# A change to a kernel

A Trainium2 kernel in Tile. Each change is traced through the code before it is run; then its result is given, and at the end why.

## The inputs

From the reference program:

~~~python
D_MODEL = 1024
BATCH = 1
SEQ = 512
DEPTH = 2
NORM_EPS = 1e-6
D_FF = 256 * ((8 * D_MODEL // 3 + 255) // 256)
CHUNK = 64
MIX_W = D_MODEL
M_DH = 64
M_W = MIX_W // 4
M_HEADS = M_W // M_DH
R_DH = 64
R_W = MIX_W // 4
R_HEADS = R_W // R_DH
ROPE_BASE = 10000.0
G_DH = 128
G_W = MIX_W - M_W - R_W
G_HEADS = G_W // G_DH
CONV_K = 4
IN_SIZES = (M_W, M_W, M_W, M_W, M_HEADS, M_HEADS,
            R_W, R_W, R_W, R_W,
            G_W, G_W, G_W, G_W, G_HEADS, G_HEADS)
IN_W = sum(IN_SIZES)
DEPTH_2 = 1
SSM_EXPAND = 2
SSM_D_INNER = SSM_EXPAND * D_MODEL
SSM_HEAD_DIM = 64
SSM_HEADS = SSM_D_INNER // SSM_HEAD_DIM
SSM_GROUPS = 4
SSM_HEADS_PER_GROUP = SSM_HEADS // SSM_GROUPS
SSM_D_STATE = 128
SSM_CONV = 4
SSM_CHUNK = 128
SSM_BC_DIM = SSM_GROUPS * SSM_D_STATE
SSM_CONV_DIM = SSM_D_INNER + 2 * SSM_BC_DIM
SSM_NORM_GROUP = SSM_D_INNER // SSM_GROUPS
SSM_DT_MIN = 0.001
SSM_DT_MAX = 0.1
LRU_WIDTH = 1280
LRU_BLOCKS = 10
LRU_BLOCK = LRU_WIDTH // LRU_BLOCKS
def setup_inputs(seed=0):
    out = dict(first_inputs(seed))
    for name, value in second_inputs(seed + 1).items():
        if name != "x":
            out[name + "_2"] = value
    return out
def setup_inputs(seed=0):
    import zlib
    import numpy as np
    out = dict(_drawn_inputs(seed))
    spreads = {}
    factors = {'m_i_bias': 64.0,
     'm_out_norm': 6.273,
     'r_out_norm': 5.619,
     'g_out_norm': 4.0,
     'ffn2_norm': 4.186,
     'ssm_conv_b_2': 3.849,
     'lru_b_r_2': 57.633,
     'lru_b_i_2': 33.076}
    for name, (base, spread) in spreads.items():
        noise = np.random.default_rng([zlib.crc32(name.encode()), seed]).standard_normal(out[name].shape)
        drawn = base * np.exp(spread * noise) if base else spread * noise
        out[name] = __import__('jax').numpy.asarray(drawn.astype(out[name].dtype))
    for name, factor in factors.items():
        out[name] = (out[name] * factor).astype(out[name].dtype)
    return out
~~~

## The kernel

This version passes the check below. Parts that the changes do not touch are left out, as marked.

~~~python
from contextlib import ExitStack
import numpy as np
import concourse.bass as bass
import concourse.tile as tile
from concourse import mybir
from concourse._compat import with_exitstack
F32 = mybir.dt.float32
F32R = mybir.dt.float32r
AF = mybir.ActivationFunctionType
ALU = mybir.AluOpType
AX = mybir.AxisListType
PE = mybir.EngineType.PE
# ... lines 13 to 15 left out
P = 128
S = 512
NT = S // P
DM = 1024
KB = DM // P
DFF = 2816
FB = DFF // P
DEPTH = 2
# ... lines 24 to 29 stand in the diff
RATE = 0.8
PACE = [0.8, 1.1, 1.0, 0.7]
LPACE = 0.8
LRU = [range(0, 4), range(4, 7), range(7, 10)]
LRU_STARTS = [0, 2, 5]
MH, MD = 4, 64
GH = 4
SH, SP_, SG, SN = 32, 64, 4, 128
# ... lines 38 to 46 left out
def column_layout():
# ... lines 48 to 52 left out
    for l in range(DEPTH):
        add(f"ffn1_{l}", KB)
        add(f"mix_{l}", KB)
        add(f"ffn2_{l}", KB)
        add(f"conv_{l}", 12 * 4)
        add(f"onorm_{l}", KB)
        add(f"rbias_{l}", 1)
    add("norm1", KB)
    add("norm2", KB)
    add("normf", KB)
    add("final", KB)
# ... lines 64 to 78 left out
    add("done", 1)
    return cols, n
COLS, NCOL = column_layout()
CONSTS = ["ident", "ones", "zmask", "causal", "blocks", "m16", "m32", "m64", "perm"]
TABLES = ["cos", "sin", "ret0", "ret1", "ret2", "ret3", "scan1", "scan2"]
def constants():
    p = np.arange(P)[:, None]
    n = np.arange(P)[None, :]
    out = {"ident": (p == n), "ones": np.ones((P, P)), "zmask": np.where(p <= n, 0.0, -BIG), "causal": p <= n}
    for s in (16, 32, 64):
        out[f"m{s}"] = ((p // s) % 2 == 1) & (n // s == p // s - 1)
    out["blocks"] = p // BS == n // BS
    half = MD // 2
    perm = np.zeros((P, P))
    for m in range(P):
        if m % MD < half:
            perm[m + half, m] = -1.0
        else:
            perm[m - half, m] = 1.0
    out["perm"] = perm
    consts = np.stack([np.asarray(out[c], np.float32) for c in CONSTS], axis=1)
    f32 = np.float32
    inv = f32(10000.0) ** (-np.arange(0, MD, 2, dtype=f32) / f32(MD))
    ang = (np.arange(S, dtype=f32)[None, :] * inv[np.arange(P) % half][:, None]).astype(np.float64)
    tabs = {"cos": np.cos(ang), "sin": np.sin(ang)}
    pos = np.arange(S)[None, :] - np.arange(P)[:, None]
    for h in range(MH):
        lg = np.float64(np.log1p(-f32(2.0) ** f32(-5 - h)).astype(f32))
        tabs[f"ret{h}"] = np.where(pos >= 0, np.exp(np.maximum(pos, 0) * lg) * MD ** -0.5, 0.0)
    chunk = (np.arange(S) % P != 0).astype(f32)
    sc = np.zeros((P, S))
    sc[ROW_F:ROW_F + 4] = 1.0
    sc[ROW_G:ROW_G + 4] = chunk
    tabs["scan1"] = sc
    sc = np.zeros((P, S))
    sc[SH:2 * SH] = chunk
    tabs["scan2"] = sc
# ... lines 116 to 134 stand in the diff
        self.cols = self.const.tile([P, NCOL], F32, name="cols")
        nc.sync.dma_start(self.cols, a["cols"])
        self.ealog = self.const.tile([P, DEPTH + 1], F32, name="ealog")
        nc.scalar.activation(self.ealog, self.cols[:, COLS["alog"]:COLS["alog"] + DEPTH + 1], AF.Exp)
        self.h = []
        for k in range(KB):
# ... lines 141 to 148 stand in the diff
        return self.cst[:, CONSTS.index(name), :]
    def cb(self, name, n=NT):
        return self.c(name).unsqueeze(1).to_broadcast([P, n, P])
    def col(self, name, i=0, rows=slice(0, P)):
        j = COLS[name] + i
        return self.cols[rows, j:j + 1]
    def slot(self, name, dt=F32, shape=(P, S)):
        return self.slots.tile(list(shape), dt, name=name, tag="s")
    def mini(self, name, n, tag=None, bufs=4):
        return self.tiny.tile([P, n], F32, name=name, tag=tag or f"t{n}", bufs=bufs)
# ... lines 159 to 176 stand in the diff
        assert o + n <= UNIT
# ... lines 178 to 187 stand in the diff
            wh, wl = self.weight(key + (k,))
            st, en = first and j == 0, last and j == len(xs) - 1
            nc.tensor.matmul(ps, lhsT=wh, rhs=xh, start=st, stop=False)
            nc.tensor.matmul(ps, lhsT=wh, rhs=xl, start=False, stop=False)
            nc.tensor.matmul(ps, lhsT=wl, rhs=xh, start=False, stop=en)
    def mm3_abreast(self, outs, xs):
        for j, x in enumerate(xs):
            for ps, key in outs:
                self.mm3(ps, key, [x], first=j == 0, last=j == len(xs) - 1)
    def split(self, src, name):
        hi, lo = self.slot(name + "h", F32R), self.slot(name + "l", F32R)
        self.nc.scalar.activation(hi, src, AF.Copy)
        self.nc.vector.tensor_tensor(lo, src, hi.bitcast(F32), ALU.subtract)
        return hi, lo
    def rsqrt(self, dst, src, scale, tmp, eps=EPS):
        nc = self.nc
        v, t, r = tmp("rv"), tmp("rt"), tmp("rr")
        nc.vector.tensor_scalar(v, src, scale, eps, ALU.mult, ALU.add)
        with self.tc.manual_schedule(engines={ACT}):
            nc.scalar.activation(t, v, AF.Ln)
            nc.scalar.activation(r, t, AF.Exp, scale=-0.5)
        nc.vector.tensor_tensor(t, r, r, ALU.mult)
        nc.vector.scalar_tensor_tensor(t, v, -0.5, t, ALU.mult, ALU.mult)
        nc.vector.scalar_tensor_tensor(dst, t, 1.5, r, ALU.add, ALU.mult)
    def rsqrt_small(self, dst, src, scale, eps, tmp):
        nc = self.nc
        v, t = tmp("rv"), tmp("rt")
        one = dst.shape[-1] == 1
        nc.vector.tensor_scalar(v, src, scale, eps, ALU.mult, ALU.add)
# ... lines 217 to 229 left out
    def silu2(self, x):
        t = self.slot("th")
        self.nc.scalar.activation(t, x, AF.Tanh, scale=0.5)
        self.nc.vector.scalar_tensor_tensor(x, t, 1.0, x, ALU.add, ALU.mult)
    def scaled(self, k, gain):
        nc = self.nc
        h, g = self.h[k], self.col(gain, k)
        hi, lo = self.slot("xh", F32R), self.slot("xl", F32R)
        nc.scalar.activation(hi, h, AF.Copy, scale=g)
        nc.vector.scalar_tensor_tensor(lo, h, g, hi.bitcast(F32), ALU.mult, ALU.subtract)
        return k, hi, lo
    def squares(self, k, acc):
        nc = self.nc
        sq = self.slot("sq")
        nc.scalar.activation(sq, self.h[k], AF.Square)
        if acc is None:
            return sq
        new = self.slot("sqa")
        nc.gpsimd.tensor_tensor(new, acc, sq, ALU.add)
        return new
    def total(self, *terms):
        ps = self.ps("nps", tag="mx")
        for i, t in enumerate(terms):
            self.nc.tensor.matmul(ps, lhsT=self.c("ones"), rhs=t, start=i == 0, stop=i == len(terms) - 1)
        return ps
    def root_tok(self, row, scale=1.0 / DM, eps=EPS):
# ... lines 256 to 259 left out
        nc.vector.tensor_reduce(t, v3(d), AX.X, ALU.add)
        rt = self.mini("rtc", NT, tag="rtc", bufs=2)
        self.rsqrt_small(rt, t, scale, eps, lambda n: self.mini(n, NT))
        return rt
    def norm(self, gain):
        xs, acc = [], None
        for k in range(KB):
            xs.append(self.scaled(k, gain))
            acc = self.squares(k, acc)
        r, ps = self.slot("R"), self.total(acc)
        self.rsqrt(r, ps, 1.0 / DM, self.slot)
        return xs, r, ps
    def norm_of_norm(self, gain1, gain2):
        nc = self.nc
        xs, acc1, acc2 = [], None, None
        for k in range(KB):
            acc1 = self.squares(k, acc1)
            nc.scalar.activation(self.h[k], self.h[k], AF.Copy, scale=self.col(gain1, k))
            xs.append(self.scaled(k, gain2))
            acc2 = self.squares(k, acc2)
        r, v = self.slot("R"), self.slot("v2")
        ps1, ps2 = self.total(acc1), self.total(acc2)
        nc.vector.tensor_scalar(v, ps1, EPS / DM, EPS * EPS, ALU.mult, ALU.add)
        nc.vector.scalar_tensor_tensor(v, ps2, 1.0 / DM, v, ALU.mult, ALU.add)
        self.rsqrt(r, v, 1.0, self.slot, eps=0.0)
        return xs, r, v, ps1
    def first_root(self, m):
        nc = self.nc
        r = self.slot("R1")
        self.rsqrt(r, m.ps1, 1.0 / DM, self.slot)
        yield
        for k in range(KB):
            nc.gpsimd.tensor_tensor(self.h[k], self.h[k], r, ALU.mult)
    def by_token(self, m, *args):
# ... lines 294 to 329 stand in the diff
        return ps
    def tok_step(self, out, key, xs, j):
        nc = self.nc
        k, xh, xl = xs[j]
        wh, wl = self.weight(key + (k,), 4)
        for t in range(NT):
            sl = slice(t * P, (t + 1) * P)
            nc.tensor.matmul(out[t], lhsT=xh[:, sl], rhs=wh, start=j == 0, stop=False)
            nc.tensor.matmul(out[t], lhsT=xl[:, sl], rhs=wh, start=False, stop=False)
            nc.tensor.matmul(out[t], lhsT=xh[:, sl], rhs=wl, start=False, stop=j == len(xs) - 1)
    def transpose4(self, src, name):
        ps = self.ps(name, (P, NT, P), tag="mx")
        for t in range(NT):
            self.nc.tensor.transpose(ps[:, t], src[:, t * P:(t + 1) * P], self.c("ident"))
        return ps
    def softplus(self, t, tmp):
# ... lines 346 to 348 left out
        nc.scalar.activation(e, e, AF.Exp, scale=-1.0)
        nc.vector.tensor_scalar(w, e, 1.0, None, ALU.add)
        yield
        with self.tc.manual_schedule(engines={ACT}):
            nc.scalar.activation(l, w, AF.Ln)
            nc.vector.scalar_tensor_tensor(w, w, 1.0, e, ALU.subtract, ALU.subtract)
            nc.scalar.activation(e, l, AF.Exp, scale=-1.0)
        yield
        nc.vector.tensor_tensor(w, w, e, ALU.mult)
        nc.vector.tensor_tensor(l, l, w, ALU.subtract)
# ... lines 359 to 361 left out
    def conv(self, ps, r, wname, wi, bias=None):
        nc = self.nc
        x = self.slot("cpad", shape=(P, S + 4))
        nc.gpsimd.memset(x[:, 0:4], 0.0)
        nc.vector.tensor_tensor(x[:, 4:], ps, r, ALU.mult)
        acc = self.slot("cacc")
        w = lambda j: self.col(wname, wi * 4 + j)
        if bias is None:
            nc.scalar.activation(acc, x[:, 4:], AF.Copy, scale=w(3))
        else:
            nc.scalar.activation(acc, x[:, 4:], AF.Identity, scale=w(3), bias=bias)
        for j in (2, 1, 0):
            nc.vector.scalar_tensor_tensor(acc, x[:, 1 + j:1 + j + S], w(j), acc, ALU.mult, ALU.add)
        return acc
# ... lines 376 to 379 left out
    def finish(self, psT, gain, gate, out, j):
        y = self.slot("yf")
        self.nc.vector.scalar_tensor_tensor(y, psT, gain, gate, ALU.mult, ALU.mult)
        out.append((j,) + self.split(y, "y"))
    def fill(self, n=1):
        self.due += n * self.pace
        n = int(self.due)
        self.due -= n
# ... lines 388 to 394 left out
    def drain(self, gen=None):
        while self.queue and (gen is None or any(g is gen for g in self.queue)):
            self.advance(1)
    def lockstep(self, gens, starts=None, fills=None):
        gens = list(zip(starts or [0] * len(gens), gens))
        i = 0
        while gens:
# ... lines 402 to 408 stand in the diff
        ps = self.proj(("small", l), xs)
        self.lockstep([self.rows1(m, ps), self.by_token(m, total), self.values(m)])
        self.queue = [self.retention(m), self.mlstm(m)]
# ... lines 412 to 417 stand in the diff
        for b in blocks[:wave]:
            pds[b] = self.ps("pd")
            self.mm3(pds[b], key + (b,), y[:-late], last=False)
        for b in blocks:
            first = b not in pds
            if first:
                pds[b] = self.ps("pd")
            self.mm3(pds[b], key + (b,), y if first else y[-late:], first=first)
            yield b, pds[b]
    def rows1(self, m, ps):
# ... lines 428 to 430 left out
        nc.vector.tensor_scalar(t, t, self.col(f"rbias_{l}"), self.col("rsign"), ALU.add, ALU.mult)
# ... lines 432 to 434 left out
        nc.vector.tensor_scalar(mul, self.ealog[:, l:l + 1], self.col("rneg_g"), self.col("rneg"), ALU.mult, ALU.add)
# ... lines 436 to 441 left out
        m.drow = self.dram.tile([P, S], F32, name="drow", tag="drow")
        nc.sync.dma_start(m.drow, rows)
        yield
        tok = self.slot("rowT", shape=(P, NT, P))
        nc.vector.tensor_copy(tok, self.transpose4(rows, "rowT"))
        tcol = lambda row, n=4: tok[:, :, row:row + n]
        tiny = lambda name: self.tiny.tile([P, NT, 4], F32, name=name, tag=name, bufs=2)
# ... lines 449 to 453 left out
        nc.vector.tensor_tensor(m.aj, tcol(ROW_I), tcol(ROW_F), ALU.subtract)
# ... lines 455 to 459 left out
    def gate(self, m, key):
        ps = self.proj(key, m.xs)
        g = self.slot("gate")
# ... lines 463 to 465 left out
    def delta(self, m, h):
# ... lines 467 to 472 left out
            ps = self.ps(name, (P, NT, P), tag="mx")
# ... lines 474 to 520 left out
        nc.vector.tensor_tensor(v3(d), v3(aT), self.cb("blocks"), ALU.mult)
# ... lines 522 to 525 left out
        A, X, t = sq3(ax[:, 0:BS * BS]), sq3(ax[:, BS * BS:2 * BS * BS]), sq3(tmp[:, 0:BS * BS])
# ... lines 527 to 539 left out
        for j in range(BS - 1):
            n, w = BS - 1 - j, j + 1
            col, row = A[:, j, w:].unsqueeze(2), X[:, j, 0:w].unsqueeze(1)
# ... lines 543 to 557 left out
        for s in (16, 32, 64):
# ... lines 559 to 569 left out
            if s == 16:
                gate = self.gate(m, ("gz", l, h))
# ... lines 572 to 576 left out
        for c in range(NT):
            with self.tc.manual_schedule(engines={PE}):
                pu = self.ps("pu", (P, P), tag="mx")
# ... lines 580 to 636 left out
        ps = self.ps("pv", (d, S), tag="mx")
# ... lines 638 to 641 left out
        ps = self.ps("pvt", (P, NT, d), tag="mx")
# ... lines 643 to 648 left out
        ps = self.transpose4(yt, "yT")
# ... lines 650 to 656 left out
        m.V = []
        for t, ps in enumerate(out):
# ... lines 659 to 664 left out
    def mlstm(self, m):
# ... lines 666 to 668 left out
        for h in range(MH):
            b, half = divmod(h, 2)
# ... lines 671 to 680 left out
            A = fb
# ... lines 682 to 705 left out
            num = self.weighted(w, [v[:, h * (MD + 1):(h + 1) * (MD + 1)] for v in m.V], MD + 1)
# ... lines 707 to 711 left out
            nc.vector.tensor_tensor(v3(yt)[:, :, half * MD:(half + 1) * MD], num[:, :, 0:MD], s.unsqueeze(2).to_broadcast([P, NT, MD]), ALU.mult)
            yield
            if half:
                ps = self.proj(("mo", l, b), m.xs)
                gate = self.slot("gate")
                nc.vector.tensor_tensor(gate, ps, r, ALU.mult)
                nc.scalar.activation(gate, gate, AF.Tanh, scale=0.5)
                nc.gpsimd.tensor_scalar(gate, gate, 1.0, 0.5, ALU.add, ALU.mult)
                self.by_pair(m, yt, b, b, gate)
                yield
    def retention(self, m):
# ... lines 723 to 725 left out
        for b in range(2):
            for name in ("rk", "rq"):
# ... lines 728 to 731 left out
                pr = self.ps("rot", tag="mx")
# ... lines 733 to 743 left out
            for half in range(2):
                h = 2 * b + half
# ... lines 746 to 750 left out
                w = self.scores(k[half], q, fn)
                yield
                v0 = MH * (MD + 1) + h * MD
                num = self.weighted(w, [v[:, v0:v0 + MD] for v in m.V], MD)
                s = self.norm_scale(num, NT, MD, half=True)
                nc.vector.tensor_tensor(v3(yt)[:, :, half * MD:(half + 1) * MD], num, s.unsqueeze(2).to_broadcast([P, NT, MD]), ALU.mult)
                yield
# ... lines 758 to 764 stand in the diff
        m.gb = self.tiny.tile([P, 16], F32, name="gb", tag="gb", bufs=1)
        nc.vector.tensor_scalar(m.gb, self.cols[:, COLS["gbias"]:COLS["gbias"] + 16], 0.5, None, ALU.mult)
        ps = self.proj(("dt",), xs)
        groups = [self.ssd_group(m, g) for g in range(SG)]
        for d in groups:
            d.z = self.ssd_z(m, d)
        self.lockstep([self.rows2(m, ps), self.by_token(m, v, 1.0, 0.0), groups[0].z])
        gates, decay = self.gates(m, 1), self.lru_decay(m)
        self.queue = [self.first_root(m), decay, gates]
        for _ in self.ssd_proj(m, groups[0]):
            self.fill(1)
        self.drain(decay)
        self.advance(2)
        self.lockstep([self.ssd_prep(m, groups[0], 0)])
        for g, d in enumerate(groups):
            nxt = groups[g + 1] if g + 1 < SG else None
            last = self.ssd_proj(m, nxt) if nxt else self.lru_proj(m, range(4))
            self.queue = [last] + ([nxt.z] if nxt else [])
            if g:
                self.queue.append(self.ssd_out(m, groups[g - 1]))
            self.queue.append(gates)
            self.pace, self.due = PACE[g], 0.0
            end = self.ssd(m, d, nxt, last)
        def finish():
            yield from end
            self.queue += [self.ssd_out(m, groups[-1]), self.gates(m, 0)]
        self.drain(last)
        yl = []
        self.pace = LPACE
        self.lockstep([finish()] + [self.lru(m, b, yl) for b in LRU], [2] + LRU_STARTS)
        self.pace = 1.0
        self.drain()
        mix = []
        for j, ps in self.out_proj(("w_out_lru",), yl, range(KB)):
            t = self.slot("mixt")
            nc.vector.scalar_tensor_tensor(t, m.gl[j], 1.0, ps, ALU.add, ALU.mult)
# ... lines 801 to 806 stand in the diff
    def rows2(self, m, ps):
        nc = self.nc
        t = self.slot("rowt")
        nc.vector.tensor_tensor(t, ps, m.r, ALU.mult)
        nc.vector.tensor_scalar(t, t, self.col("dtb"), None, ALU.add)
# ... lines 812 to 814 left out
        nc.vector.tensor_scalar(mul, self.ealog[:, DEPTH:], self.col("dneg"), self.col("done"), ALU.mult, ALU.add)
# ... lines 816 to 820 left out
        m.drow = self.dram.tile([P, S], F32, name="drow", tag="drow")
        nc.sync.dma_start(m.drow, rows)
        yield
        m.tok = tok = self.slot("rowT", shape=(P, NT, P))
# ... lines 825 to 829 left out
    def ssd_group(self, m, g):
        d = type("Group", (), dict(g=g, x={}, z=None, zt=[], st=None, y=None, chunk={}))
        return d
    def ssd_proj(self, m, d):
        g = d.g
        for name, key, i in [("B", ("B", g), 16 + g), ("C", ("C", g), 20 + g)] + [(b, ("xs", 4 * g + b), 4 * g + b) for b in range(4)]:
            ps = self.proj(key, m.xs)
            d.x[name] = self.conv(ps, m.r, "sconv", i, bias=self.col("sconvb", i))
            self.silu2(d.x[name])
            yield
    def ssd_z(self, m, d):
        out = [self.ps("pt") for _ in range(NT)]
        for kk in range(KB):
# ... lines 843 to 845 left out
        for t, ps in enumerate(out):
            a = self.slot("z")
            self.nc.scalar.activation(a, ps, AF.Tanh, scale=m.rth[:, t:t + 1])
            self.nc.gpsimd.tensor_scalar(a, a, 1.0, m.rth[:, t:t + 1], ALU.add, ALU.mult)
            self.nc.vector.tensor_tensor(a, ps, a, ALU.mult)
            d.zt.append(a)
    def ssd_out(self, m, d):
        nc = self.nc
        for j in range(KB):
            ps = self.ps("pd")
            self.mm3(ps, ("w_out_ssm", j), d.y)
            if m.acc[j] is None:
                m.acc[j] = self.slot("acc")
                nc.vector.tensor_copy(m.acc[j], ps)
# ... lines 860 to 863 left out
    def ssd_prep(self, m, d, c):
        nc, g = self.nc, d.g
        R = SH // SG
# ... lines 867 to 885 left out
        nc.scalar.activation(v3(xt), px, AF.Copy, scale=0.5)
# ... lines 887 to 893 left out
        if c < NT - 1:
# ... lines 895 to 898 left out
            xe = self.slot("xe")
# ... lines 900 to 920 left out
    def ssd_main(self, m, d, c):
        nc, g = self.nc, d.g
        R = SH // SG
# ... lines 924 to 934 left out
        pd = self.ps("pdg", tag="mx")
# ... lines 936 to 944 left out
        nc.scalar.activation(sq, xt, AF.Copy, scale=s)
        yield
        yield
        py = self.transpose4(sq, "pyT")
# ... lines 949 to 953 left out
        for b in range(4):
            _, yh, yl = d.y[b]
            nc.scalar.activation(yh[:, sl], yf[:, b * P:(b + 1) * P], AF.Copy)
            nc.vector.tensor_tensor(yl[:, sl], yf[:, b * P:(b + 1) * P], yh[:, sl].bitcast(F32), ALU.subtract)
    def ssd(self, m, d, nxt, last):
# ... lines 959 to 969 left out
        if nxt:
            self.drain(last)
            self.lockstep([self.ssd_prep(m, nxt, 0), main[-1]])
            self.drain(nxt.z)
# ... lines 974 to 1007 left out
    def lru(self, m, blocks, out):
# ... lines 1009 to 1014 left out
        for b in blocks:
# ... lines 1016 to 1028 left out
            nc.scalar.activation(th, rg, AF.Tanh, scale=m.hc[:, b:b + 1], bias=m.hc[:, b:b + 1])
            nc.gpsimd.tensor_scalar(th, th, 1e-37, 2.0, ALU.max, ALU.min)
            nc.scalar.activation(rg, rg, AF.Exp, scale=m.cc[:, b:b + 1], bias=m.cc[:, b:b + 1])
            gts[b] = rg, ig, th
            yield
        with self.tc.manual_schedule(engines={ACT}):
            for b in blocks:
                nc.scalar.activation(gts[b][2], gts[b][2], AF.Ln)
            for b in blocks:
                nc.scalar.activation(gts[b][2], gts[b][2], AF.Exp, scale=0.5, bias=m.lq)
        yield
        for b in blocks:
# ... lines 1041 to 1051 left out
            nc.scalar.activation(w, w, AF.Tanh, scale=float(np.sqrt(2.0 / np.pi)))
            nc.vector.scalar_tensor_tensor(w, w, 1.0, t, ALU.add, ALU.mult)
            nc.vector.tensor_tensor(hs, hs, w, ALU.mult)
            out.append((b,) + self.split(hs, "yl"))
            yield
    def final(self, gain):
        nc = self.nc
        acc = None
        for k in range(KB - 1):
            acc = self.squares(k, acc)
        terms = [acc, self.squares(KB - 1, None)]
        tot = self.ps("tot", (P, NT), tag="mx")
        for t in range(NT):
            for i, sq in enumerate(terms):
                nc.tensor.matmul(tot[:, t:t + 1], lhsT=sq[:, t * P:(t + 1) * P], rhs=self.c("ones")[:, 0:1], start=i == 0, stop=i == 1)
        rt = self.mini("rtc", NT, tag="rtc", bufs=2)
        self.rsqrt_small(rt, tot, 1.0 / DM, EPS, lambda n: self.mini(n, NT))
        for k in range(KB):
            nc.scalar.activation(self.h[k], self.h[k], AF.Copy, scale=self.col(gain, k))
        for i in range(2):
            for t in range(NT):
                ps = self.ps("hT", (P, 4, P), tag=("mm", "mx")[i])
                for k in range(4):
                    nc.tensor.transpose(ps[:, k], self.h[4 * i + k][:, t * P:(t + 1) * P], self.c("ident"))
                y = self.slot("y")
                v = y.rearrange("p (k n) -> p k n", k=4)
                if t % 2:
                    nc.scalar.activation(v, ps, AF.Copy, scale=rt[:, t:t + 1])
                else:
# ... lines 1081 to 1112 stand in the diff
    if n == "small":
        _, l, k = key
        t = np.zeros((P, P), np.float32)
        for row, name in ((ROW_I, "mi"), (ROW_F, "mf"), (ROW_G, "ga"), (ROW_B, "gb")):
            t[:, row:row + 4] = block(i["w_in"][l], k, OFF[name], 4)
        return t
    if n == "mvrv":
        _, l, k, j = key
        return block(i["w_in"][l], k, OFF["mv" if j < 2 else "rv"] + (j % 2) * P)
    if n in OFF:
        _, l, m, k = key
        return block(i["w_in"][l], k, OFF[n] + m * P)
    if n == "dt":
        t = np.zeros((P, P), np.float32)
        t[:, 0:SH] = t[:, SH:2 * SH] = block(i["w_in_2"][0], key[1], OFF2["dt"], SH)
        return t
    if n == "z":
        _, g, k, j = key
        return block(i["w_in_2"][0], k, OFF2["z"] + (4 * g + j) * P)
    if n in OFF2:
        _, m, k = key
        return block(i["w_in_2"][0], k, OFF2[n] + m * P)
    if n in ("lwr", "lwi"):
        return i["lru_w_r_2" if n == "lwr" else "lru_w_i_2"][0][key[1]]
    if n in ("w_out_ssm", "w_out_lru", "w_out2"):
        _, m, k = key
        return block(i[{"w_out_ssm": "w_out_ssm_2", "w_out_lru": "w_out_lru_2", "w_out2": "w_out_2"}[n]][0], k, m * P)
    _, l, m, k = key
    if n == "down2":
        return block(i["w_ffn_out_2"][0], k, m * P)
    return block(i["w_ffn_in_2"][0], k, (m if n == "gate2" else FB + m) * P)
def pack_columns(i):
    c = np.zeros((P, NCOL), np.float32)
    def put(name, v):
        v = np.asarray(v, np.float32)
        c[:, COLS[name]:COLS[name] + v.shape[0]] = v.T
    def rows(name, at, v, j=0):
        c[at:at + len(v), COLS[name] + j] = v
    blk = lambda v: np.asarray(v).reshape(-1, P)
    taps = lambda w: np.asarray(w).reshape(4, -1, P).transpose(1, 0, 2).reshape(-1, P)
    for l in range(DEPTH):
        put(f"ffn1_{l}", blk(i["ffn1_norm"][l]))
        put(f"mix_{l}", blk(i["mix_norm"][l]))
        put(f"ffn2_{l}", blk(i["ffn2_norm"][l]))
        put(f"conv_{l}", taps(i["g_conv"][l]))
        put(f"onorm_{l}", np.concatenate([blk(i[n][l]) for n in ("m_out_norm", "r_out_norm", "g_out_norm")]))
# ... lines 1159 to 1162 left out
    put("final", blk(i["final_norm"]))
    put("norm1", blk(i["norm1_w_2"][0]))
    put("norm2", blk(i["norm2_w_2"][0]))
    put("normf", blk(i["norm_f_w_2"]))
# ... lines 1167 to 1178 left out
    one = np.ones(4, np.float32)
    c[:, COLS["rsign"]] = 1.0
    rows("rsign", ROW_F, -one)
    rows("rsign", ROW_B, -one)
    rows("rneg", ROW_F, -one)
    rows("rneg", ROW_B, -one)
    rows("rneg_g", ROW_G, -one)
# ... lines 1186 to 1201 stand in the diff
        "dskip": np.repeat(i["ssm_d_2"][0], SP_).reshape(SG, -1).copy(),
    }
    nc = bacc.Bacc("TRN2", target_bir_lowering=False, num_devices=1)
# ... lines 1205 to 1214 stand in the diff
~~~

## The check

Each version is built for the chip and then run in the instruction-level simulator with its race detector on. The run must end, and the outputs must be finite and agree with the reference within bounds. A version can fail by a data race, a semaphore race, a deadlock, NaN or inf, wrong values, a read of memory that it has not written, or a refusal by the build. The simulator fills memory that was never written with NaN and refuses most reads of bytes that still belong to an earlier tile. Tile gives a tile its slot at its first write; tiles of one tag take their slots in the order in which the code first writes them, while other ready work may be reordered; a deadlock over slots is found when the kernel is built. The race detector takes semaphore waits and drains, with what follows from them, as order. Queue order serves between TensorE's matmuls and transposes, except in the row-tile case below; on another engine it does not order a compute instruction's write after an earlier compute instruction's read, whatever the distance. It also counts as data races, when nothing orders them, two engines on one PSUM bank and 32-partition quadrant, reads included; two matmuls from different row tiles of one tiling mode into one bank and quadrant; and two Pool instructions in which different Q7 cores both read or both write the same 16 partitions, the cores being counted from each operand's start partition. A wait on an engine's compute instruction covers its earlier compute instructions. Most reads of SBUF or PSUM bytes last written under another tensor's name are refused, padding included.

## Change 1, to the kernel above

~~~diff
--- before.py
+++ after.py
@@ -24,6 +24,13 @@
 EPS = 1e-6
 BIG = 1e30
 UNIT = 8
+SLOTS = 63
+WBUFS = 12
+HT = S // 2
+ENDS = (3, 7)
+LEAD = 8
+MIX1, MIX2 = 328, 912
+FFNS = [(tuple(f"ffn{i}_w_{w}" for w in ("gate", "up", "down")), l) for l in range(2) for i in (1, 2)] + [(("gate2", "up2", "down2"), 0)]
 BS = 16
 NB = P // BS
 STARTS = [0, 6, 10, 14]
@@ -116,19 +123,19 @@
     tables = np.stack([np.asarray(tabs[t], f32) for t in TABLES])
     return np.ascontiguousarray(consts), np.ascontiguousarray(tables)
 class Builder:
-    def __init__(self, ctx, tc, a, out, parts=None):
+    def __init__(self, ctx, tc, a, out):
         self.tc, self.nc, self.a, self.out = tc, tc.nc, a, out
         self.keys = []
         self.units = {}
-        self.n_units = a["ws"].shape[0]
-        self.parts = parts
+        self.quads, self.stage, self.first = [], 0, None
+        self.planned = self.bound = 0
         nc = self.nc
         pool = lambda n, b, **k: ctx.enter_context(tc.tile_pool(name=n, bufs=b, **k))
         self.const = pool("const", 1)
         self.hpool = pool("h", 1)
-        self.wpool = pool("w", 2)
+        self.wpool = pool("w", WBUFS)
         self.queue, self.pace, self.due = [], 1.0, 0.0
-        self.slots = pool("slots", 71)
+        self.slots = pool("slots", SLOTS)
         self.tiny = pool("tiny", 4)
         self.psum = pool("psum", 1, space=bass.MemoryType.PSUM)
         self.dram = pool("dram", 2, space=bass.MemoryType.DRAM)
@@ -141,8 +148,8 @@
             t = self.hpool.tile([P, S], F32, name=f"h{k}")
             nc.sync.dma_start(t, a["xT"][:, k])
             self.h.append(t)
-            if k in (0, 2, 4):
-                self.load_unit(k // 2)
+            if k == 1:
+                self.ahead()
         self.cst = self.const.tile([P, len(CONSTS), P], F32, name="cst")
         nc.sync.dma_start(self.cst, a["consts"])
     def c(self, name):
@@ -159,18 +166,25 @@
     def ps(self, name, shape=(P, S), tag="mm"):
         bufs = 4
         return self.psum.tile(list(shape), F32, name=name, tag=tag, bufs=bufs)
+    def wtile(self, name, dt=F32):
+        return self.wpool.tile([P, UNIT * P], dt, name=name, tag="w")
+    def parts_of(self, src):
+        hi, lo = self.wtile("whi", F32R), self.wtile("wlo", F32R)
+        self.nc.scalar.activation(hi, src, AF.Copy)
+        self.nc.vector.tensor_tensor(lo, src, hi.bitcast(F32), ALU.subtract)
+        return hi, lo
     def load_unit(self, u):
-        if u in self.units or u >= self.n_units:
+        if u in self.units or u >= self.bound:
             return
-        nc = self.nc
-        raw = self.wpool.tile([P, UNIT * P], F32, name="wraw", tag="wraw", bufs=2)
-        nc.sync.dma_start(raw, self.a["ws"][u])
-        hi = self.wpool.tile([P, UNIT, P], F32R, name="whi", tag="whi", bufs=3)
-        lo = self.wpool.tile([P, UNIT, P], F32R, name="wlo", tag="wlo", bufs=3)
-        f = lambda t: t.rearrange("p a b -> p (a b)")
-        nc.scalar.activation(f(hi), raw, AF.Copy)
-        nc.vector.tensor_tensor(f(lo), raw, f(hi).bitcast(F32), ALU.subtract)
-        self.units[u] = (hi, lo)
+        raw = self.wtile("wraw")
+        self.nc.sync.dma_start(raw, self.a["ws"][u])
+        self.units[u] = self.parts_of(raw)
+    def stream(self, tiles):
+        self.planned += tiles
+        self.bound = -(-self.planned // UNIT)
+    def begin(self, tiles):
+        self.stream(tiles)
+        self.load_unit(self.planned // UNIT - tiles // UNIT)
     def weight(self, key, n=1):
         i = len(self.keys)
         u, o = divmod(i, UNIT)
@@ -178,10 +192,10 @@
         self.load_unit(u)
         self.load_unit(u + 1)
         hi, lo = self.units[u]
+        self.units = {i: t for i, t in self.units.items() if i >= u}
         for j in range(n):
             self.keys.append(key + (j,) if n > 1 else key)
-        f = lambda t: t[:, o:o + n].rearrange("p a b -> p (a b)")
-        return f(hi), f(lo)
+        return hi[:, o * P:(o + n) * P], lo[:, o * P:(o + n) * P]
     def mm3(self, ps, key, xs, first=True, last=True):
         nc = self.nc
         for j, (k, xh, xl) in enumerate(xs):
@@ -294,36 +308,174 @@
         m.rt, m.rth = self.root_tok(*args), self.mini("rth", NT, tag="rth", bufs=2)
         self.nc.vector.tensor_scalar(m.rth, m.rt, 0.5, None, ALU.mult)
         yield
-    def ffn(self, gain, names, l, factor):
-        nc = self.nc
-        xs, r, _ = self.norm(gain)
-        half = FB // 2
-        for f0 in (0, half):
-            hid = []
-            ahead = {}
-            if f0 == 0:
-                for f in range(2):
-                    ahead[f] = self.ps("pg"), self.ps("pu", tag="mx")
-                self.mm3_abreast([(ahead[f][i], (names[i], l, f)) for f in range(2) for i in range(2)], xs)
-            for f in range(f0, f0 + half):
-                if f in ahead:
-                    pg, pu = ahead[f]
-                else:
-                    pg, pu = self.ps("pg"), self.ps("pu", tag="mx")
-                    self.mm3(pg, (names[0], l, f), xs)
-                    self.mm3(pu, (names[1], l, f), xs)
-                g, u = self.slot("g"), self.slot("u")
-                nc.vector.tensor_tensor(g, pg, r, ALU.mult)
-                nc.vector.tensor_tensor(u, pu, r, ALU.mult)
-                s = self.slot("sg")
-                nc.scalar.activation(s, g, AF.Silu)
-                y = self.slot("hid")
-                nc.vector.tensor_tensor(y, s, u, ALU.mult)
-                hid.append((f,) + self.split(y, "hid"))
-            for m in range(KB):
-                pd = self.ps("pd", tag=("mm", "mx")[m % 2])
-                self.mm3(pd, (names[2], l, m), hid)
-                nc.vector.scalar_tensor_tensor(self.h[m], pd, factor, self.h[m], ALU.mult, ALU.add)
+    def load_quad(self, key):
+        nc, q = self.nc, len(self.quads)
+        self.quads.append(key)
+        src = self.a["wq"][q]
+        w = type("Quad", (), dict(sums=self.wtile("wsum"), a11=self.slot("wa"), rest=self.wtile("wrest"), part={}))
+        nc.sync.dma_start(w.sums, src[:, 0:1024])
+        nc.sync.dma_start(w.a11, src[:, 0:512])
+        nc.sync.dma_start(w.rest, src[:, 1024:2048])
+        nc.gpsimd.dma_start(w.sums, src[:, 512:1536], accum_op=ALU.add)
+        return w
+    def prepare(self, w, p):
+        nc = self.nc
+        if p in w.part:
+            return
+        lo, hi = slice(0, 512), slice(512, 1024)
+        if p == "a":
+            w.part["a"] = self.split(w.a11, "wa")
+        elif p in "ce":
+            t = self.parts_of(w.sums)
+            w.part["e"], w.part["c"] = [x[:, lo] for x in t], [x[:, hi] for x in t]
+        elif p == "b":
+            w.part["b"] = self.split(w.rest[:, hi], "wb")
+        elif p == "d":
+            w.s2 = self.slot("ws")
+            nc.gpsimd.tensor_tensor(w.s2, w.sums[:, lo], w.rest[:, lo], ALU.add)
+            w.part["d"] = self.split(w.s2, "wd")
+        else:
+            self.prepare(w, "b")
+            self.prepare(w, "d")
+            nc.vector.tensor_tensor(w.rest[:, hi], w.rest[:, hi], w.s2, ALU.add)
+            t = self.parts_of(w.rest)
+            w.part["g"], w.part["f"] = [x[:, lo] for x in t], [x[:, hi] for x in t]
+    def split_to(self, out, src):
+        hi, lo = out
+        self.nc.scalar.activation(hi, src, AF.Copy)
+        self.nc.vector.tensor_tensor(lo, src, hi.bitcast(F32), ALU.subtract)
+    def halves(self, gain):
+        nc = self.nc
+        lo, hi = slice(0, HT), slice(HT, S)
+        xs, acc = [], None
+        for i in range(KB // 2):
+            x = {}
+            if i % 2 == 0:
+                b11 = self.slot("bh", F32R), self.slot("bl", F32R)
+            xe, xo, n, t = (self.slot(v) for v in ("xe", "xo", "n", "t"))
+            nn, tt, bb = ((self.slot(v + "h", F32R), self.slot(v + "l", F32R)) for v in ("n", "t", "b"))
+            x["a"] = [v[:, (lo, hi)[i % 2]] for v in b11]
+            x["c"], x["d"] = ([v[:, s] for v in nn] for s in (lo, hi))
+            x["e"], x["g"] = ([v[:, s] for v in tt] for s in (lo, hi))
+            x["b"], x["f"] = ([v[:, s] for v in bb] for s in (lo, hi))
+            nc.scalar.activation(xe, self.h[2 * i], AF.Copy, scale=self.col(gain, 2 * i))
+            acc = self.squares(2 * i, acc)
+            self.split_to(x["a"], xe[:, lo])
+            nc.vector.tensor_tensor(n[:, lo], xe[:, lo], xe[:, hi], ALU.subtract)
+            self.split_to(x["c"], n[:, lo])
+            nc.scalar.activation(xo, self.h[2 * i + 1], AF.Copy, scale=self.col(gain, 2 * i + 1))
+            acc = self.squares(2 * i + 1, acc)
+            nc.vector.scalar_tensor_tensor(n[:, hi], n[:, lo], -1.0, xo[:, hi], ALU.mult, ALU.subtract)
+            self.split_to(x["d"], n[:, hi])
+            self.split_to(bb, xo)
+            nc.vector.tensor_tensor(t[:, lo], xo[:, hi], xe[:, hi], ALU.subtract)
+            nc.vector.scalar_tensor_tensor(t[:, hi], n[:, hi], -1.0, xo[:, lo], ALU.mult, ALU.subtract)
+            self.split_to(tt, t)
+            xs.append(x)
+        return xs, acc
+    def product(self, m, p, xs):
+        nc = self.nc
+        self.prepare(m.w, p)
+        wh, wl = m.w.part[p]
+        bank = "X" if p in "adeg" else "W" if p in "cf" else "V"
+        if p in "acb":
+            m.ps[bank] = self.ps(f"p{bank}", tag="mm" if bank == "X" else "mx")
+        X, W, V = (m.ps[b][:, 0:HT] if b in m.ps else None for b in "XWV")
+        ps = m.ps[bank][:, 0:HT]
+        for j, x in enumerate(xs):
+            xh, xl = x[p]
+            for i, (a, b) in enumerate(((wh, xh), (wh, xl), (wl, xh))):
+                nc.tensor.matmul(ps, lhsT=a[:, j * P:(j + 1) * P], rhs=b, start=p in "acb" and j + i == 0,
+                                 stop=j == len(xs) - 1 and i == 2, skip_group_check=True)
+        lo, hi = slice(0, HT), slice(HT, S)
+        if p == "a":
+            m.snap = self.slot("snap")
+            nc.scalar.activation(m.snap[:, lo], X, AF.Copy)
+        elif p == "d":
+            nc.scalar.activation(m.snap[:, hi], X, AF.Copy)
+        elif p == "b":
+            m.o = [self.slot("o"), self.slot("o")]
+            nc.vector.tensor_tensor(m.o[0][:, lo], V, m.snap[:, lo], ALU.add)
+        elif p == "e":
+            m.o2 = self.slot("oq")
+            nc.vector.tensor_tensor(m.o2[:, hi], X, W, ALU.add)
+        elif p == "f":
+            nc.vector.tensor_tensor(m.o[0][:, hi], W, m.snap[:, hi], ALU.add)
+            nc.vector.tensor_tensor(m.o[0], m.o[0], m.r, ALU.mult)
+        elif p == "g":
+            o = m.o[1]
+            nc.vector.scalar_tensor_tensor(o[:, lo], X, -1.0, m.r[:, lo], ALU.mult, ALU.mult)
+            nc.vector.scalar_tensor_tensor(o[:, hi], m.o2[:, hi], -1.0, m.r[:, hi], ALU.mult, ALU.mult)
+    def steps(self, n):
+        s = lambda *t: [(i, p) for i, ps in t for p in ps]
+        yield s((0, "ac"), (1, "ac"), (0, "db"), (1, "d"), (0, "e"))
+        yield s((2, "ac"), (0, "fg"), (1, "eb"), (2, "d"), (1, "fg"))
+        for i in range(3, n):
+            yield s((i, "ac"), (i - 1, "eb"), (i, "d"), (i - 1, "fg"))
+        yield s((n - 1, "be"))
+        yield s((n - 1, "fg"))
+    def ahead(self):
+        names, l = FFNS[self.stage]
+        self.stage += 1
+        self.first = [self.load_quad((names[i], l, 0)) for i in range(2)]
+        for p in "ac":
+            for w in self.first:
+                self.prepare(w, p)
+    def ffn(self, gain, names, l, factor, nxt):
+        nc = self.nc
+        n = 2 * (FB // 2)
+        pairs = [type("Pair", (), dict(key=(names[i % 2], l, i // 2), ps={}, w=None)) for i in range(n)]
+        for m, w in zip(pairs, self.first):
+            m.w = w
+        self.first = None
+        steps = list(self.steps(n))
+        flat = [t for s in steps for t in s]
+        xs, acc = self.halves(gain)
+        done, hid, part, due = 0, [], [], None
+        def down(blocks, ks, first=True, last=True):
+            for mm in blocks:
+                if first:
+                    pds[mm] = self.ps("pd", tag=("mm", "mx")[mm % 2])
+                self.mm3(pds[mm], (names[2], l, mm), ks, first=first, last=last)
+                if last:
+                    nc.vector.scalar_tensor_tensor(self.h[mm], pds[mm], factor, self.h[mm], ALU.mult, ALU.add)
+        pds = {}
+        for k, step in enumerate(steps):
+            for i, p in step:
+                for j, q in flat[done:done + LEAD]:
+                    if pairs[j].w is None:
+                        pairs[j].w = self.load_quad(pairs[j].key)
+                    self.prepare(pairs[j].w, q)
+                if done == 4:
+                    r = self.slot("R")
+                    self.rsqrt(r, self.total(acc), 1.0 / DM, self.slot)
+                    for m in pairs:
+                        m.r = r
+                done += 1
+                m = pairs[i]
+                self.product(m, p, xs)
+                if p == "g" and i % 2 == 0:
+                    for o in m.o:
+                        nc.scalar.activation(o, o, AF.Silu)
+                elif p == "g":
+                    for j, (g, u) in enumerate(zip(pairs[i - 1].o, m.o)):
+                        nc.vector.tensor_tensor(g, g, u, ALU.mult)
+                        hid.append((i - 1 + j,) + self.split(g, "hid"))
+                    if i // 2 in ENDS:
+                        part, hid, due = hid, [], k + 2
+            if due is not None and k == due - 1 or k == len(steps) - 2:
+                self.stream(KB * (len(part) if k == due - 1 else len(hid) + 2))
+                self.load_unit(len(self.keys) // UNIT)
+            if k == due:
+                down(range(KB), part)
+                part = []
+            if k == len(steps) - 2:
+                early = list(hid)
+                down([0], early, last=False)
+        down(range(1, 4), early, last=False)
+        down(range(4), hid[len(early):], first=False)
+        nxt()
+        down(range(4, KB), hid)
     def proj(self, key, xs):
         ps = self.ps("pj")
         self.mm3(ps, key, xs)
@@ -402,7 +554,7 @@
             gens = [(s, g) for s, g in gens if s > i or next(g, "end") != "end"]
             self.fill(fills(i) if fills else 1)
             i += 1
-    def mixer1(self, l):
+    def mixer1(self, l, nxt):
         nc = self.nc
         xs, r, total = self.norm(f"mix_{l}")
         m = type("Mix", (), dict(l=l, xs=xs, r=r, y=[]))
@@ -412,6 +564,8 @@
         self.lockstep([self.delta(m, h) for h in range(GH)], STARTS, lambda i: int((i + 1) * RATE) - int(i * RATE))
         self.drain()
         for mm, pd in self.out_proj(("w_out", l), m.y, range(KB)):
+            if mm == 2:
+                nxt()
             nc.vector.tensor_tensor(self.h[mm], pd, self.h[mm], ALU.add)
     def out_proj(self, key, y, blocks, late=2, wave=4):
         blocks, pds = list(blocks), {}
@@ -758,7 +912,7 @@
             gate = self.gate(m, ("rg", l, b))
             self.by_pair(m, yt, b, 2 + b, gate)
             yield
-    def mixer2(self):
+    def mixer2(self, nxt):
         nc = self.nc
         xs, r, v, ps1 = self.norm_of_norm("final", "norm1")
         m = type("Mix", (), dict(xs=xs, r=r, ps1=ps1, acc=[None] * KB, u={}, gl=[]))
@@ -801,6 +955,8 @@
             nc.gpsimd.tensor_tensor(t, t, m.acc[j], ALU.add)
             mix.append((j,) + self.split(t, "mix"))
         for j in range(KB):
+            if j == 4:
+                nxt()
             ps = self.ps("pd")
             self.mm3(ps, ("w_out2", j), mix)
             nc.vector.scalar_tensor_tensor(self.h[j], ps, 0.5, self.h[j], ALU.mult, ALU.add)
@@ -1081,32 +1237,28 @@
                     nc.vector.tensor_scalar(v, ps, rt[:, t:t + 1], None, ALU.mult)
                 nc.sync.dma_start(self.out[t * P:(t + 1) * P, i * S:(i + 1) * S], y)
     def build(self):
-        run = lambda n: self.parts is None or n in self.parts
+        last = lambda: None
+        mix1 = lambda: self.begin(MIX1)
         for l in range(DEPTH):
-            if run(f"ffn1_{l}"):
-                self.ffn(f"ffn1_{l}", ("ffn1_w_gate", "ffn1_w_up", "ffn1_w_down"), l, 0.5)
-            if run(f"mix_{l}"):
-                self.mixer1(l)
-            if run(f"ffn2_{l}"):
-                self.ffn(f"ffn2_{l}", ("ffn2_w_gate", "ffn2_w_up", "ffn2_w_down"), l, 0.5)
-        if run("mix2"):
-            self.mixer2()
-        if run("ffn"):
-            self.ffn("norm2", ("gate2", "up2", "down2"), 0, 1.0)
-        if run("final2"):
-            self.final("normf")
-        else:
-            for k in range(KB):
-                self.nc.sync.dma_start(self.out[:, k], self.h[k])
+            names = lambda i: tuple(f"ffn{i}_w_{w}" for w in ("gate", "up", "down"))
+            self.ffn(f"ffn1_{l}", names(1), l, 0.5, mix1)
+            self.mixer1(l, self.ahead)
+            self.ffn(f"ffn2_{l}", names(2), l, 0.5, self.ahead if l == 0 else lambda: self.begin(MIX2))
+        self.mixer2(self.ahead)
+        self.keys += [("pad",)] * (-len(self.keys) % UNIT)
+        self.ffn("norm2", ("gate2", "up2", "down2"), 0, 1.0, last)
+        self.final("normf")
 @with_exitstack
-def tile_blocks(ctx: ExitStack, tc: tile.TileContext, a, out, parts=None):
-    b = Builder(ctx, tc, a, out, parts)
+def tile_blocks(ctx: ExitStack, tc: tile.TileContext, a, out):
+    b = Builder(ctx, tc, a, out)
     b.build()
-    return b.keys
+    return b.keys, b.quads
 def block(w, k, c, n=P):
     return w[k * P:(k + 1) * P, c:c + n]
 def weight_tile(i, key):
     n = key[0]
+    if n == "pad":
+        return np.zeros((P, P), np.float32)
     if n in ("ffn1_w_gate", "ffn1_w_up", "ffn1_w_down", "ffn2_w_gate", "ffn2_w_up", "ffn2_w_down", "w_out"):
         _, l, m, k = key
         return block(i[n][l], k, m * P)
@@ -1186,16 +1338,21 @@
     rows("dneg", SH, -np.ones(SH, np.float32))
     rows("done", 0, np.ones(SH, np.float32))
     return c
-N_TILES = 4204
+N_TILES = 2 * MIX1 + MIX2 + 5 * FB * KB
+N_QUADS = 5 * FB
+def quad_row(i, key):
+    name, l, f = key
+    return np.concatenate([weight_tile(i, (name, l, 2 * f + m, k + 2 * j)) for m, k in ((0, 0), (1, 0), (1, 1), (0, 1)) for j in range(KB // 2)], axis=1)
 def kernel(**inputs):
     import concourse.bacc as bacc
     from concourse.bass_utils import run_bass_kernel_spmd
     i = {k: np.asarray(v) for k, v in inputs.items()}
-    n_units = -(-N_TILES // UNIT)
+    n_units = N_TILES // UNIT
     consts, tables = constants()
     arrays = {
         "xT": np.ascontiguousarray(i["x"][0].T.reshape(KB, P, S).transpose(1, 0, 2)),
         "ws": np.zeros((n_units, P, UNIT * P), np.float32),
+        "wq": np.zeros((N_QUADS, P, 2 * UNIT * P), np.float32),
         "cols": pack_columns(i),
         "consts": consts,
         "tables": tables,
@@ -1205,10 +1362,12 @@
     aps = {n: nc.dram_tensor(n, a.shape, F32, kind="ExternalInput").ap() for n, a in arrays.items()}
     out = nc.dram_tensor("out", (S, DM), F32, kind="ExternalOutput").ap()
     with tile.TileContext(nc) as tc:
-        keys = tile_blocks(tc, aps, out)
-    assert len(keys) == N_TILES, len(keys)
+        keys, quads = tile_blocks(tc, aps, out)
+    assert len(keys) == N_TILES and len(quads) == N_QUADS, (len(keys), len(quads))
     for j, key in enumerate(keys):
         u, o = divmod(j, UNIT)
         arrays["ws"][u, :, o * P:(o + 1) * P] = weight_tile(i, key)
+    for q, key in enumerate(quads):
+        arrays["wq"][q] = quad_row(i, key)
     r = run_bass_kernel_spmd(nc, [arrays], core_ids=[0])
     return r.results[0]["out"][None]
~~~

### Trace

1. The diff in order.
- Constants: `SLOTS = 63` (was 71), `WBUFS = 12`, `HT = 256`, `ENDS`, `LEAD`, `MIX1`, `MIX2`, `FFNS`.
- `__init__`: one weight tag "w"; `ahead()` runs at k == 1.
- `wtile`, `parts_of`, `load_unit`, `stream`, `begin`, `weight`: units of 1024 columns, limited by `bound`.
- `load_quad`, `prepare`: weight quads from `wq`, one accumulating DMA, sums on Pool and VectorE.
- `halves`, `product`, `steps`, `ffn`: gate and up become a seven-product scheme; bank X in tag mm, W and V in tag mx.
- Mixers: call `nxt()` near their ends.
- `build`, `quad_row`, `kernel`: key padding, array `wq`, counts.

2. Space. The old weight pool held 2 + 3 + 3 = 8 tiles of 4096 bytes, 32768. The new one holds 12, or 49152, so growth is 16384. Eight slots go; the largest printed slot is `cpad`, 516 × 4 = 2064 bytes, and 8 × 2064 = 16512. The sum does not grow.

3. Counts. Old tiles: 4204 − 5 × 528 = 1564 for the mixers; 1564 − 656 = 908 for mixer 2, which the pad keys raise to 912. Each ffn now streams 22 × 8 = 176, so 656 + 912 + 880 = 2448, the new `N_TILES`. `hid` reaches 8 blocks at pair 7, 8 at pair 15 and 6 at the end; streams are 64, 64 and 48, again 176. There are 23 steps, k = 0 to 22; pair 7 ends at k = 7, so `due` = 9 and the stream comes at 8. At k = 21 `len(hid) + 2` is 4 + 2 = 6. All are multiples of 8, so `begin` names the right first unit. `ahead` runs five times, in the order of `FFNS`, and quads 0 and 1 of each ffn follow all 22 of the previous one. Closed.

4. Weight contents. `quad_row` gives columns A11, A21, A22, A12, 512 each. `sums` is loaded with [A11, A21], then `nc.gpsimd.dma_start(w.sums, src[:, 512:1536], accum_op=ALU.add)` adds [A21, A22]. The Trainium skill's DMA page allows accumulation only on SWDGE, and this is Pool's queue. It also warns that an accumulate beside another write of the same bytes needs the first DMA's semaphore; both name the tile `w.sums`, so Tile tracks the order. Hence e = A11+A21, c = A21+A22, d = e+A22, f = A12+d, g = A22. `prepare` for "f" or "g" forces b and d first, so the b split reads A12 before `w.rest[:, hi]` is overwritten.

5. Algebra. `n.lo` = B11−B12, `n.hi` = B12−B11−B22, `t.lo` = B22−B12, `t.hi` = B11−B12+B22−B21. With the lower row of A negated this is the Winograd form. X holds P1, then P1+P6, then adds P7, then A22·t.hi. W holds P5, then P5+P3. V holds P2. Then C11 = V + snap.lo and C12 = W + snap.hi; the lower row is negated by the −1.0 in "g". "e" always precedes "f" for one pair: step 1 has (0,"e") earlier in step 0, a middle trip is `(i - 1, "eb"), (i, "d"), (i - 1, "fg")`, the last is "be" then "fg". So W is still P5 when "e" reads it. The intended values are right.

6. Accumulation flags. Starts come only on a, c and b at j + i = 0, and each of X, W, V has its own full 2 KiB tile. Products d, e, g reopen X without start, so they add where the bits are set. Reads of X between groups are tracked by Tile; no other start touches the bank while it lives.

7. PSUM slots. First step: mx takes W0, W1, then `nps` before d0, then V0. W2 takes a slot freed by `nps` or V0, with W0 waiting for f0 behind it; nothing needed lies ahead. A steady step holds at most W_i, W_{i−1} and one V, and mm holds two X. At `down` one X and one W remain, leaving three of each tag. At the end pd0, pd2 with X21, and pd1, pd3 with W21, also fit.

8. Weight slots. After `ahead`, two quads hold sums, rest and the c/e pair, 8 tiles. With current and next unit at 2 each that is 12. The following `raw` and hi take the current unit's two slots and lo waits for the next unit's matmuls, which need only tiles already made. In the ffn a quad's `sums` ends at d and `rest` at f/g, so earlier products free what later ones want. No cycle found.

9. "s" slots, at the end of step k = 9, before `down`. xs hold 4 × 6 + 4 (two shared `b11` pairs) = 28, R is 1, the pending part 16. The lead has made b10 (2), a11 (2), wd11 (2), ws11 (1); snap10 is 1. That is 53. Pair 8 and 9 outputs add 4 and the first hid split 2: 59. The second split follows release of the first g and u, so again 59, under 63. The mixers' peak with 63 rests on left-out lines, so it stays open.

10. Operands of the new instructions. Are all legal?
- a and d snapshots: ScalarE, one PSUM input.
- "b": V from PSUM, snap from SBUF. "f": W from PSUM, snap from SBUF. "g": X from PSUM, `m.r` from SBUF.
- Pool's add reads `sums` and `rest`, both SBUF.
- "e": `nc.vector.tensor_tensor(m.o2[:, hi], X, W, ALU.add)`. X is `m.ps["X"][:, 0:HT]` and W is `m.ps["W"][:, 0:HT]`; both come from `self.ps`, hence from the PSUM pool.

The Trainium skill's PSUM page says a VectorE instruction may take at most one tensor input from PSUM; given two, the chip reads the second as zeros and reports no error.

11. Does a line rescue it? No copy of W into SBUF precedes "e"; `snap` holds only X. Neither operand is a pointer scalar, since each is [128, 256], and `tensor_tensor` is not among the excepted pairs. So the instruction breaks the rule on every schedule, 22 times per ffn. Were it executed as the chip does, C22 would lose P5 and the second token half of every odd hidden block would be wrong. A checking builder meets the fault sooner, when it sees the instruction. Whether this builder checks it is not printed.

12. Weighing. Counts, algebra, flags and ffn slot orders close; the mixers under 63 slots are an open but lesser risk. The certain fault is "e" with two PSUM tensor inputs. The forecast is a refusal of that operand pair at build, with wrong values the alternative if it is executed with a zeroed second input; a check blind to the rule would let the version through.

Verdict before the run: the build refuses it (chance of passing: 33 in 100).

### Result

The version was refused by the build.

~~~text
AssertionError: tensor_tensor: in0 and in1 cannot both be in PSUM; an instruction reads at most one non-scalar input from PSUM (copy one to SBUF first)
  line 1254, in tile_blocks: b.build()
  line 1244, in build: self.ffn(f"ffn1_{l}", names(1), l, 0.5, mix1)
  line 456, in ffn: self.product(m, p, xs)
  line 401, in product: nc.vector.tensor_tensor(m.o2[:, hi], X, W, ALU.add)
~~~

## Trying a fix

Steps 10 and 11 found it: in0 and in1 at line 401 are X and W. P5 must reach SBUF before "f" extends W; `m.o2[:, hi]` can hold it. Separately, `mixer2` rebinds its parameter `nxt` to None in the group loop before `nxt()`, so the parameter needs another name.

~~~diff
--- before.py
+++ after.py
@@ -399,5 +399,6 @@
         elif p == "e":
             m.o2 = self.slot("oq")
-            nc.vector.tensor_tensor(m.o2[:, hi], X, W, ALU.add)
+            nc.scalar.activation(m.o2[:, hi], W, AF.Copy)
+            nc.vector.tensor_tensor(m.o2[:, hi], X, m.o2[:, hi], ALU.add)
         elif p == "f":
             nc.vector.tensor_tensor(m.o[0][:, hi], W, m.snap[:, hi], ALU.add)
@@ -913,5 +914,5 @@
             self.by_pair(m, yt, b, 2 + b, gate)
             yield
-    def mixer2(self, nxt):
+    def mixer2(self, follow):
         nc = self.nc
         xs, r, v, ps1 = self.norm_of_norm("final", "norm1")
@@ -957,5 +958,5 @@
         for j in range(KB):
             if j == 4:
-                nxt()
+                follow()
             ps = self.ps("pd")
             self.mm3(ps, ("w_out2", j), mix)
~~~

The addition now has one PSUM input, and Tile orders the ScalarE copy before it and before the matmuls of "f". The renamed parameter survives the group loop, whose last trip sets `nxt` to None, so `ahead` runs at j == 4. No tile, slot or key is added. The mixers' peak under 63 slots and a deadlock found only at scheduling remain the open risks. A pass is likelier than not. Chance of passing: 70 in 100.

The patched version deadlocked.

~~~text
DeadlockException: Deadlock detected!
Tile xe_25034 (needed by I-25035, InstTensorTensor from kernel.py::1057) is waiting for a slot of tag 's' of pool 'slots' (bufs=63); all of that tag's slots are held by Bt_24943, R_22483, acc_24724, acc_24739, acc_24760, acc_24775, acc_24828, acc_24843, acc_24864, acc_24879, cacc_24172, cacc_24231, cacc_24273, cacc_24342, cacc_24411, cacc_24470, csb_24952, csb_24953, csb_25010, csb_25011, dskip_24950, gr_23021, gr_23097, gr_23131, gr_23165, gr_23235, gr_23285, gr_23319, gr_23994, rowT_22722, st_24981, xd_24967, xd_25025, xh_22386, xh_22397, xh_22410, xh_22423, xh_22436, xh_22449, xh_22462, xh_ [cut]
Tile pj_25276 (needed by I-25283, InstMatmult from kernel.py::204) is waiting for a slot of tag 'mm' of pool 'psum' (bufs=4); all of that tag's slots are held by pj_25037, pj_25096, pj_25138, pj_25207.
[cut]
~~~

### A second try, on top of the first

The operand and name faults are gone; the build now reaches scheduling, where a slot deadlock they hid shows. xe_25034, probably the `xe` of `ssd_prep`, finds all 63 slots of tag s held; pj_25276 likewise finds four held mm banks. The list is cut, but it shows the xh tiles of `norm_of_norm`, eight hi and lo pairs kept through `mixer2`. `SLOTS = 63` set it off: the mixer passed with 71, and the eight were given to "w". That tag's twelve tiles serve the mixer's weights alone, where eight sufficed before. A repair must return eight slots without more space. One 1024-column w tile holds one 512-column pair, so four pairs there free exactly eight; `mixer1` was scheduled and can stay unchanged.

~~~diff
--- before.py
+++ after.py
@@ -246,8 +246,12 @@
         self.nc.scalar.activation(t, x, AF.Tanh, scale=0.5)
         self.nc.vector.scalar_tensor_tensor(x, t, 1.0, x, ALU.add, ALU.mult)
-    def scaled(self, k, gain):
+    def scaled(self, k, gain, wide=False):
         nc = self.nc
         h, g = self.h[k], self.col(gain, k)
-        hi, lo = self.slot("xh", F32R), self.slot("xl", F32R)
+        if wide:
+            both = self.wtile("xw", F32R)
+            hi, lo = both[:, 0:S], both[:, S:2 * S]
+        else:
+            hi, lo = self.slot("xh", F32R), self.slot("xl", F32R)
         nc.scalar.activation(hi, h, AF.Copy, scale=g)
         nc.vector.scalar_tensor_tensor(lo, h, g, hi.bitcast(F32), ALU.mult, ALU.subtract)
@@ -290,5 +294,5 @@
             acc1 = self.squares(k, acc1)
             nc.scalar.activation(self.h[k], self.h[k], AF.Copy, scale=self.col(gain1, k))
-            xs.append(self.scaled(k, gain2))
+            xs.append(self.scaled(k, gain2, k < 4))
             acc2 = self.squares(k, acc2)
         r, v = self.slot("R"), self.slot("v2")
~~~

While the inputs live, 63 slots plus four wide tiles match the former 71, and eight w tiles remain for weights, the earlier 2 + 3 + 3. The inputs should end before `follow()` asks for eight quad tiles beside two units. New risks are a left-out use that rejects a slice, and a peak in the lru phase after the inputs end, when only 63 slots exist. Wrong values in the seven products are still untested. A pass is likelier than not. Chance of passing: 66 in 100.

The patched version passed the check.

The pass confirms the three mends together; the patched version was not run on a chip, and no mend passed alone. The patch cures the faults and keeps the seven-product scheme. It adds a ScalarE copy per pair, and `mixer2` gives up four spare w tiles. One correction: "serve the mixer's weights alone" holds only until `follow()`, when `ahead` takes w tiles for two quads. The words "kept through `mixer2`" are too wide: no line after `mix = []` reads `m.xs`. That `mixer1` was scheduled was inferred, not printed. That a repair "must return eight slots" was not shown either: 71 slots had sufficed, and no count between 63 and 71 was run.

## Why change 1 failed

The rule that decides is that a VectorE instruction takes at most one tensor input from PSUM, as the Trainium skill's PSUM page states. Before the change, each gate or up product in `ffn` left PSUM beside `r`, and each down product beside `self.h[m]`, both SBUF operands.

Two further faults lay behind it. A Python assignment to a parameter's name replaces the argument for the rest of the function, so `mixer2` lost its callback.

The third was space: a tag needs as many slots as the tiles that must live at once, and moving slots to another pool lowers that limit for every phase.

On a chip. The build refuses this version, so no program exists and nothing reaches a chip.

The trace in hindsight. Step 10 decided the refusal: both inputs of "e" are PSUM slices; step 11 found no rescue.

Step 3 is false in "`ahead` runs five times": `mixer2` rebinds `nxt` to None before calling it, so four calls could run (one in `__init__`, two from `mixer1`, one from the first `ffn2`) and the fifth would be a call of None.

Step 12 is false in "a check blind to the rule would let the version through": that call would still stop the build, and behind it the slots would deadlock. Its "lesser risk" in the mixers was therefore a real fault. Step 9 had left that peak open; the first try's run showed the deadlock, and the patched version passes with `SLOTS` still 63.

To carry over. When a change adds a VectorE instruction with two tensor inputs, trace each tensor input to its pool and allow at most one from PSUM. When it adds a parameter to a function, check that the body does not assign to that name before the parameter's last use. When it moves slots to another pool, recount the peak of every phase that shares them, not only the rewritten one.
